# A change to a kernel

A Trainium2 kernel in raw Bass. Each change is traced through the code before it is run; then its result is given, and at the end why.

## The inputs

From the reference program:

~~~python
D_MODEL = 1024
BATCH = 1
SEQ = 512
DEPTH = 1
HEAD_DIM = 64
A_HEADS = 8
A_Q_RANK = 256
A_V_LATENT = 128
IDX_HEADS = 8
IDX_DIM = 64
B_HEADS = 8
D_FF = 2816
MAX_TOPK = 256
Q_BLOCK = 128
ROPE_THETA = 10000.0
EPS = 1e-6
A_WIDTH = A_HEADS * HEAD_DIM
B_WIDTH = B_HEADS * HEAD_DIM
IN_SPLITS = (A_Q_RANK, HEAD_DIM, A_V_LATENT, IDX_DIM, IDX_HEADS,
             B_WIDTH, B_WIDTH, B_WIDTH, D_MODEL, D_MODEL)
IN_COLS = sum(IN_SPLITS)
RET_HEADS = 8
RET_DK = 64
RET_DV = 128
DN_HEADS = 8
DN_DK = 128
DN_DV = 128
CHUNK = 128
SHORT_CONV = 4
FFN_CONV = 3
ROPE_BASE = 10000.0
GN_EPS = 1e-5
RET_QK = RET_HEADS * RET_DK
RET_V = RET_HEADS * RET_DV
DN_QK = DN_HEADS * DN_DK
DN_V = DN_HEADS * DN_DV
SPLITS = (RET_QK, RET_QK, RET_V, RET_V, DN_QK, DN_QK, DN_V, DN_V, DN_HEADS, DN_HEADS, D_MODEL, D_MODEL)
D_IN = sum(SPLITS)
DN_CONV_CH = 2 * DN_QK + DN_V
_drawn_inputs = setup_inputs
def setup_inputs(seed=0):
    out = dict(first_inputs(seed))
    for name, value in second_inputs(seed + 1).items():
        if name != "x":
            out[name + "_2"] = value
    return out
def setup_inputs(seed=0):
    import zlib
    import numpy as np
    out = dict(_drawn_inputs(seed))
    spreads = {}
    factors = {'g_ffn1': 3.939,
     'g_mix': 3.41,
     'g_cq': 6.108,
     'g_q_a': 8.0,
     'g_k_a': 8.0,
     'g_ffn2': 5.961,
     'ret_norm_g_2': 31.368,
     'dn_norm_g_2': 34.552,
     'ffn_conv_b_2': 64.0,
     'g_mix_2': 4.381,
     'g_ffn_2': 8.0}
    for name, (base, spread) in spreads.items():
        noise = np.random.default_rng([zlib.crc32(name.encode()), seed]).standard_normal(out[name].shape)
        drawn = base * np.exp(spread * noise) if base else spread * noise
        out[name] = __import__('jax').numpy.asarray(drawn.astype(out[name].dtype))
    for name, factor in factors.items():
        out[name] = (out[name] * factor).astype(out[name].dtype)
    return out
~~~

## The kernel

This version passes the check below. Parts that the changes do not touch are left out, as marked.

~~~python
import functools
import itertools
import math
import numpy as np
import concourse.bass as bass
from concourse import mybir
F32 = mybir.dt.float32
F32R = mybir.dt.float32r
I32 = mybir.dt.int32
ALU = mybir.AluOpType
ACT = mybir.ActivationFunctionType
AX = mybir.AxisListType
P = 128
T = 512
# ... lines 15 to 24 left out
TAKEN = -3e38
TOPK = min(256, T // 4)
# ... lines 27 to 32 left out
def two_blocks_kernel(nc, A, out):
# ... lines 34 to 61 left out
    rstat = at("rstat", [P, 64])
# ... lines 63 to 65 left out
    PS = nc.alloc_psum_tensor("PS", [P, 8, 512], F32)
# ... lines 67 to 87 left out
    def dve_link(ins):
        count["d"] += 1
        ins.then_inc(dve_step, 1)
        nc.vector.wait_ge(dve_step, count["d"])
# ... lines 92 to 125 left out
    def early_act(act, stage):
        for s in range(2):
            act.wait_ge(e_in[s], 32 * (EARLY.index(stage) + 1))
            act.activation(wh[:, s, EH], raw[:, s, EH], ACT.Copy).then_inc(e_hi, 1)
    def early_pool(pool, stage):
        for s in range(2):
            pool.wait_ge(e_hi, 2 * EARLY.index(stage) + s + 1)
            pool.tensor_tensor(wl[:, s, EH], raw[:, s, EH], wh[:, s, EH].bitcast(F32), ALU.subtract).then_inc(e_lo, 1)
    def await_early(pe, stage):
        pe.wait_ge(e_lo, 2 * EARLY.index(stage) + 2)
# ... lines 136 to 259 left out
    def angles_dve(dve):
# ... lines 261 to 266 left out
        dve_link(dve.tensor_scalar(turn[:, :, :], ang[:, :, :], 1 / TWO_PI, magic, ALU.mult, ALU.add))
# ... lines 268 to 271 left out
        for c in (c1, c2, c3):
            dve_link(dve.scalar_tensor_tensor(ang[:, :, :], turn[:, :, :], -c, ang[:, :, :], ALU.mult, ALU.add))
        lim = float(np.nextafter(np.float32(math.pi), np.float32(0)))
        dve_link(dve.tensor_scalar(turn[:, :, :], ang[:, :, :], math.pi / 2, None, ALU.add))
        dve_link(dve.tensor_scalar(over[:, :, :], turn[:, :, :], math.pi, -TWO_PI, ALU.is_gt, ALU.mult))
        dve_link(dve.tensor_tensor(turn[:, :, :], turn[:, :, :], over[:, :, :], ALU.add))
# ... lines 278 to 294 left out
    def norm_act(act, n, g, u, cols):
# ... lines 296 to 298 left out
        for k in range(KD):
            act.wait_ge(x_ready, KD * n + k + 1)
            act.activation(h_hi[:, k, :], xT[:, k, :], ACT.Copy, scale=gain(g, k)).then_inc(hi_ready, 1)
# ... lines 302 to 310 left out
        if cols:
            act.activation(rcol, PS[:, 6, 0:4], ACT.Sqrt, bias=eps_c, scale=1.0 / D)
        act.activation(rstd, PS[:, 7, :], ACT.Sqrt, bias=eps_c, scale=1.0 / D).then_inc(sd_ready, 1)
# ... lines 314 to 324 left out
    def norm_dve(dve, n, g, cols):
        sq, acc, rstd = nscr[n][:, 0:2, :], nscr[n][:, 2, :], nscr[n][:, 3, :]
        for k in range(1, KD):
# ... lines 328 to 330 left out
            dve.tensor_tensor(acc, sq[:, 0, :] if k == 1 else acc, sq[:, k % 2, :], ALU.add).then_inc(sq_used, 1)
        dve.wait_ge(sd_ready, n + 1)
        if cols:
            dve.reciprocal(rcol, rcol).then_inc(rcol_set, 1)
        dve_link(dve.reciprocal(rstd, rstd))
# ... lines 336 to 470 left out
    def taps(dve, j):
# ... lines 472 to 474 left out
        for m, c in tiles:
            ins = dve.tensor_scalar(taps_out[:, m, :], taps_in[:, m, :], col(3, c), col(3, c + 44), ALU.mult, ALU.add)
        ins.then_inc(tap_a, 1)
        dve.wait_ge(tap_a, j + 1)
        for m, c in tiles:
            ins = dve.scalar_tensor_tensor(taps_out[:, m, 1:T], taps_in[:, m, 0:T - 1], col(2, c + 44),
                                           taps_out[:, m, 1:T], ALU.mult, ALU.add)
        ins.then_inc(tap_b, 1)
        dve.wait_ge(tap_b, j + 1)
        for m, c in tiles:
            ins = dve.scalar_tensor_tensor(taps_out[:, m, 2:T], taps_in[:, m, 0:T - 2], col(2, c),
                                           taps_out[:, m, 2:T], ALU.mult, ALU.add)
# ... lines 487 to 500 left out
    def down_act(act, stage, steps, before=None):
# ... lines 502 to 552 left out
    def residual(dve, stage, order, steps, scale, m):
# ... lines 554 to 557 left out
        dve.scalar_tensor_tensor(xT[:, m, :], PS[:, m, :], scale, xT[:, m, :], ALU.mult, ALU.add).then_inc(x_ready, 1)
    def down_dve(dve, stage, order, steps, scale, g):
        for m in range(KD + 4):
            if m < KD:
                residual(dve, stage, order, steps, scale, m)
# ... lines 563 to 565 left out
    PER = 64
# ... lines 567 to 576 left out
    lg, pr, pT = stack(R1, ("lg", [P, 2, T], F32), ("pr", [P, 3, T], F32), ("pT", [P, NT, 512], F32))
    soff = [None, 0, 2 * P, 5 * P, 9 * P]
    score, lgi = stack(Y_A, ("score", [P, soff[4]], F32), ("lgi", [P, 2, T], F32))
    pn, qaT, qiT, kaT, kiT, wuv, gq, gk, lower, negtri, negone = stack(
        R3, ("pn", [P, NT, 512], F32), ("qaT", [P, 4, T], F32), ("qiT", [P, 4, T], F32), ("kaT", [P, T], F32),
        ("kiT", [P, T], F32), ("wuv", [P, 8, 64], F32), ("gq", [P, 64], F32), ("gk", [P, 64], F32),
        ("lower", [P, P], F32), ("negtri", [P, P], F32), ("negone", [P, P], F32))
    drop = at("drop", [P, soff[4]], offset=R3 + 16384)
# ... lines 585 to 600 left out
    def by_act(name):
        return m1_act, M1_ACT.index(name) + 1
    b_z, b_ln, b_sp, b_spm, b_acc, b_exp, b_am, b_pv, b_hi, b_lo = (
        sem("b_" + s) for s in "z ln sp spm acc exp am pv hi lo".split())
    a_dot, a_relu, a_causal, a_lg, a_lgm, a_exp, a_pr, a_pT, a_pTev, lat_T, wv_mm, a_o, a_yhi, a_ylo = (
        sem("a_" + s) for s in "dot relu causal lg lgm exp pr pT pTev latT wv o yhi ylo".split())
# ... lines 607 to 615 left out
    def rotate(link, src, dst, heads, cs, sn):
# ... lines 617 to 627 left out
        return v.tensor_tensor(dst[:, :, :, 32:64], a, b, ALU.add)
# ... lines 629 to 652 left out
    def fill(pe, n):
        for _ in range(n):
# ... lines 655 to 659 left out
            if k == 0:
# ... lines 661 to 666 left out
                if j == GATES + 1:
                    pe.wait_ge(a_lg, 8 * NT)
# ... lines 669 to 699 left out
    def merge1_sp(sp):
# ... lines 701 to 722 left out
        sp.wait_ge(a_lg, 8 * NT)
# ... lines 724 to 744 left out
    def mid1_pool(pool):
        pool.wait_ge(x_ready, KD * 2)
        pool.memset(negone[:, :], -1.0)
        pool_link(pool.memset(lower[:, :], 0.0))
        pool.affine_select(out=negtri[:, :], in_=negone[:, :], compare_op=ALU.is_ge, fill=0.0, base=0,
                           pattern=[[-1, P]], channel_multiplier=1)
        pool.affine_select(out=lower[:, :], in_=lower[:, :], compare_op=ALU.is_ge, fill=NEG, base=0,
# ... lines 752 to 764 left out
        for i in range(1, NT):
            pool.wait_ge(a_rused, 8 * i)
            d = score[:, soff[i] + i * P:soff[i + 1]]
# ... lines 768 to 770 left out
        for p in range(4):
# ... lines 772 to 774 left out
            for h in (2 * p, 2 * p + 1):
                pool.wait_ge(b_exp, h + 1)
# ... lines 777 to 788 left out
    def fold_gain(pool, wg, fold, w, n, g):
        pool.memset(wg[:, :, n:32], 0.0)
        pool_link(pool.tensor_tensor(fold[:, :], ident[:, 0:32], ident[:, 32:64], ALU.add))
        for c in (64, 96):
            pool_link(pool.tensor_tensor(fold[:, :], fold[:, :], ident[:, c:c + 32], ALU.add))
# ... lines 794 to 867 left out
    def index_pe(pe):
        n = 0
        for i in range(1, NT):
            for h in range(8):
                r = PER * (h % 2)
                if n >= 3:
                    pe.wait_ge(a_relu, n - 2)
                nc.tensor.matmul(PS[:, dot_bank(n), 0:(i + 1) * P], qiT[r:r + PER, h // 2, i * P:(i + 1) * P],
                                 kiT[r:r + PER, 0:(i + 1) * P], start=True, stop=True).then_inc(a_dot, 1)
                if n % 2 and 5 <= n <= 19:
                    fill(pe, 1)
                n += 1
    def index_act(act):
        n = 0
        act.wait_ge(w_used, u1 + 10)
        for i in range(1, NT):
            for h in range(8):
                act.wait_ge(a_dot, n + 1)
                if n >= 2:
                    act.wait_ge(a_rused, n - 1)
                act.activation(lgi[:, n % 2, 0:(i + 1) * P], PS[:, dot_bank(n), 0:(i + 1) * P], ACT.Relu).then_inc(a_relu, 1)
                if n % 3 == 2 and 8 <= n <= 17:
                    t = n // 3 - 2
                    ins = act.activation(vb[:, t, :], PS[:, t, :], ACT.Copy)
                    if t == 3:
                        ins.then_inc(m1_act, 1)
                if n == 21:
                    gate_copy(act, act_copy, 0)
                n += 1
    def index_dve(dve):
        n = 0
        for i in range(1, NT):
            s = score[:, soff[i]:soff[i + 1]]
            for h in range(8):
                dve.wait_ge(a_relu, n + 1)
                w = widx[:, i, h:h + 1]
                if h == 0:
                    ins = dve.tensor_scalar(s, lgi[:, n % 2, 0:(i + 1) * P], w, None, ALU.mult)
                else:
                    dve.wait_ge(a_rused, n)
                    ins = dve.scalar_tensor_tensor(s, lgi[:, n % 2, 0:(i + 1) * P], w, s, ALU.mult, ALU.add)
                ins.then_inc(a_rused, 1)
                n += 1
    def topk_round(dve, n):
        i = 1 + n // (TOPK // 8)
        s = score[:, soff[i]:soff[i + 1]]
        if n % (TOPK // 8) == 0:
            dve.wait_ge(a_causal, i)
        dve_link(dve.max(rstat[:, 40:48], s))
        dve_link(dve.match_replace(s, rstat[:, 40:48], s, TAKEN))
        if (n + 1) % (TOPK // 8) == 0:
            dve_link(dve.tensor_scalar(drop[:, soff[i]:soff[i + 1]], s, -1e38, NEG, ALU.is_ge, ALU.mult))
    def scores_of(h):
        b = 3 * (h % 2)
        return PS[:, b:b + 3, :].rearrange("p a c -> p (a c)")[:, 0:SPAN]
    def pair_scores(pe, p, left, right, done):
        for j in range(NT):
            for h in (2 * p, 2 * p + 1):
                r = PER * (h % 2)
                ins = nc.tensor.matmul(scores_of(h)[:, off[j]:off[j] + wid[j]], left[r:r + PER, p, j * P:(j + 1) * P],
                                       right[r:r + PER, p, j * P:T], start=j < NT - 1, stop=False, skip_group_check=True)
        ins.then_inc(done, 1)
    def stick_pe(pe):
        fill(pe, AHEAD)
        pe.wait_ge(a_relu, 8 * (NT - 1))
        pe.wait_ge(*by_act("vb"))
        pe.wait_ge(qb_set, 1)
        for p in range(4):
            if p:
                pe.wait_ge(b_exp, 2 * p)
            pair_scores(pe, p, kbT, qbT, b_z)
            fill(pe, STICK[0])
            if p:
                stick_out(pe, p - 1)
            fill(pe, STICK[1])
            for h in (2 * p, 2 * p + 1):
                z = scores_of(h)
                pe.wait_ge(b_spm, h + 1)
                for j in range(NT):
                    for i in range(j, NT):
                        c = off[j] + (i - j) * P
                        ins = nc.tensor.matmul(z[:, c:c + wid[i]], negtri[:, :] if i == j else negone[:, :],
                                               stick[:, h % 3, off[i]:off[i] + wid[i]], start=False, stop=i == NT - 1,
# ... lines 951 to 956 stand in the diff
        pe.wait_ge(b_am, 2 * p + 2)
        if p:
            pe.wait_ge(b_lo, p)
        for j in range(NT):
            for h in (2 * p, 2 * p + 1):
                r = PER * (h % 2)
                ins = nc.tensor.matmul(PS[r:r + PER, 6, j * P:T], vb[:, j, h * PER:(h + 1) * PER],
                                       stick[:, h % 3, off[j]:off[j] + wid[j]], start=j == 0, stop=j == NT - 1,
                                       skip_group_check=True)
        ins.then_inc(b_pv, 1)
    def stick_act(act):
        rounds(act, um + 1, 1)
        for p in range(4):
            act.wait_ge(b_z, p + 1)
            for h in (2 * p, 2 * p + 1):
                e = stick[:, h % 3, :]
                if p and h % 2:
                    stick_hi(act, p - 1)
                act_link(act.activation(e, scores_of(h), ACT.Abs))
                act_link(act.activation(e, e, ACT.Exp, scale=-1.0))
                act.activation(e, e, ACT.Ln, bias=one_c).then_inc(b_ln, 1)
            for h in (2 * p, 2 * p + 1):
                act.wait_ge(b_acc, h + 1)
                act.activation(stick[:, h % 3, :], scores_of(h), ACT.Exp).then_inc(b_exp, 1)
# ... lines 981 to 986 stand in the diff
    def stick_hi(act, p):
        act.wait_ge(b_pv, p + 1)
        act.activation(yb_hi[:, p, :], PS[:, 6, :], ACT.Copy).then_inc(b_hi, 1)
    def stick_dve(dve):
        share = 3 * (TOPK // 8) // 4
        late = 3
        def softplus(h):
            e = stick[:, h % 3, :]
            dve.wait_ge(b_ln, h + 1)
            dve.scalar_tensor_tensor(e, scores_of(h), 0.0, e, ALU.max, ALU.add).then_inc(b_sp, 1)
        def low(p):
            dve.wait_ge(b_hi, p + 1)
            dve.tensor_tensor(yb_lo[:, p, :], PS[:, 6, :], yb_hi[:, p, :].bitcast(F32), ALU.subtract).then_inc(b_lo, 1)
        for p in range(4):
            gate_copy(dve, dve.tensor_copy, 2 * p + 1)
            softplus(2 * p)
            for n in range(late):
                topk_round(dve, p * share + n)
            softplus(2 * p + 1)
            if p:
# ... lines 1007 to 1026 stand in the diff
                quad = n // 4 - 1
                tiles_seen = quad // 2 + 1
                pe.wait_ge(a_pTev, quad + 1)
                pe.wait_ge(a_ylo, quad) if quad else pe.wait_ge(b_lo, 4)
                for pair in range(2):
                    for j in range(tiles_seen):
                        for h in (2 * pair, 2 * pair + 1):
                            r, v = PER * (h % 2), (4 * (quad % 2) + h) * PER
                            ins = nc.tensor.matmul(PS[r:r + 64, 6, pair * P:(pair + 1) * P], pn[:, j, v:v + PER],
                                                   pT[:, j, h * P:(h + 1) * P], start=j == 0, stop=j == tiles_seen - 1,
                                                   skip_group_check=True)
                ins.then_inc(a_o, 1)
            if 0 <= n < GS:
                i, h = n // 8, n % 8
                pe.wait_ge(a_pr, n + 1)
                for j in range(i + 1):
                    ins = pe.transpose(PS[:, 2 + j, (h % 4) * P:(h % 4 + 1) * P], pr[:, n % 3, j * P:(j + 1) * P], ident[:, :])
                ins.then_inc(a_pT, 1)
# ... lines 1045 to 1059 stand in the diff
                if n >= 4:
                    act.wait_ge(a_o, n // 4)
                act.activation(pT[:, 0:n // 8 + 1, :], PS[:, 2:3 + n // 8, :], ACT.Copy).then_inc(a_pTev, 1)
            if n >= 5 and n % 4 == 1:
                quad = n // 4 - 1
                act.wait_ge(a_o, quad + 1)
                act.activation(quad_of_y(ya_hi, quad), PS[:, 6, 0:256].rearrange("p (a b) -> p a b", a=2),
                               ACT.Copy).then_inc(a_yhi, 1)
# ... lines 1068 to 1094 stand in the diff
                for m in (1, 2, 3):
                    branch_b(dve, m)
            if n >= 5 and n % 4 == 1:
                quad = n // 4 - 1
                if quad == 0:
                    dve.wait_ge(fl_out[0], 16 * 5)
                    dve.wait_ge(fl_out[1], 16 * 5)
                dve.wait_ge(a_yhi, quad + 1)
                dve.tensor_tensor(quad_of_y(ya_lo, quad), PS[:, 6, 0:256].rearrange("p (a b) -> p a b", a=2),
                                  quad_of_y(ya_hi, quad).bitcast(F32), ALU.subtract).then_inc(a_ylo, 1)
    kd = work[:, 2048:3072].rearrange("p (t c) -> p t c", t=NT)
    def mid1_act(act):
        act.wait_ge(x_ready, KD * 2)
        act.dma_start(gq[:, :], A['g_q_a'][0].partition_broadcast(P)).then_inc(m1_dma, 16)
        act.dma_start(gk[:, :], A['g_k_a'][0].partition_broadcast(P)).then_inc(m1_dma, 16)
        act.dma_start(wuv[:, :, :], A['w_uv_a'][0].rearrange("h c d -> c h d")).then_inc(wuv_in, 16)
        rounds(act, u1 + 3, 1)
        act.wait_ge(w_used, u1 + 2)
        act.wait_ge(rcol_set, 1)
        for t in range(NT):
            ins = act.activation(pn[:, t, :], PS[:, t, :], ACT.Copy, scale=rcol[:, t:t + 1])
        ins.then_inc(m1_act, 1)
        act.wait_ge(m1_sd, 1)
        act.activation(stat[:, 0:8], stat[:, 0:8], ACT.Sqrt).then_inc(m1_sd, 1)
        rounds(act, u1 + 4, 1, 1024)
        act.wait_ge(wi_mm, 1)
        act.activation(wiT, PS[:, 3, :], ACT.Copy).then_inc(m1_act, 1)
        act.wait_ge(cq_T, 1)
        for k in range(2):
            ins = act.activation(cq_hi[:, k, :], PS[:, k, :], ACT.Copy, scale=gain(G_CQ, k))
        ins.then_inc(m1_act, 1)
        for k in range(4):
            scaled_high(act, 1, k, u1)
        act.wait_ge(w_used, u1 + 4)
        for m in range(4):
            act.activation(qbT[:, m, :], PS[:, 4 + m, :], ACT.Copy, scale=PER ** -0.5).then_inc(m1_act, 1)
        act.wait_ge(kd_T, 1)
        act.activation(kaT[:, :], PS[:, 2, :], ACT.Copy)
        act.activation(kiT[:, :], PS[:, 3, :], ACT.Copy).then_inc(m1_act, 1)
        rounds(act, u1 + 5, 1, 1024)
        act.wait_ge(k_in, 32)
        act.activation(wh[:, 0, EH], raw[:, 0, EH], ACT.Copy).then_inc(k_hi, 1)
        for k in (4, 5):
            scaled_high(act, 1, k, u1)
        rounds(act, u1 + 6, 1, 1024)
        act.wait_ge(w_used, u1 + 5)
        act.activation(work[:, 0:2048].rearrange("p (t c) -> p t c", t=NT), PS[:, 4:8, :], ACT.Square)
        act.activation(qn[:, :, :], PS[:, 4:8, :], ACT.Copy).then_inc(m1_act, 1)
        for k in (6, 7):
            scaled_high(act, 1, k, u1)
        rounds(act, u1 + 7, 1)
        act.wait_ge(m1_sd, 3)
        act.activation(stat[:, 8:40], stat[:, 8:40], ACT.Sqrt).then_inc(m1_sd, 1)
        rounds(act, u1 + 8, 1)
        act.wait_ge(lat_T, 1)
        act.activation(latT[:, :], PS[:, 0, :], ACT.Copy).then_inc(m1_act, 1)
        for t in range(NT):
            act.wait_ge(wv_mm, t + 1)
            act.activation(pn[:, t, :], PS[:, t, :], ACT.Copy).then_inc(m1_act, 1)
        act.wait_ge(w_used, u1 + 8)
        act.activation(kbT[:, :, :], PS[:, 4:8, :], ACT.Copy).then_inc(m1_act, 1)
        rounds(act, u1 + 9, 1)
        act.wait_ge(qi_T, 1)
        act.activation(qiT[:, :, :], PS[:, 4:8, :], ACT.Copy).then_inc(m1_act, 1)
        rounds(act, um, 1)
        act.wait_ge(qa_T, 1)
        act.activation(qaT[:, :, :], PS[:, 4:8, :], ACT.Copy, scale=PER ** -0.5).then_inc(m1_act, 1)
    def mid1_dve(dve):
        dve.wait_ge(*by_act("pn"))
        sqs = work[:, 0:1280].rearrange("p (t c) -> p t c", t=NT)
        dve_link(dve.tensor_tensor(sqs, pn[:, :, 0:320], pn[:, :, 0:320], ALU.mult))
        dve.tensor_reduce(stat[:, 0:4], sqs[:, :, 0:256], AX.X, ALU.add)
        dve_link(dve.tensor_reduce(stat[:, 4:8], sqs[:, :, 256:320], AX.X, ALU.add))
        dve.tensor_scalar(stat[:, 0:4], stat[:, 0:4], 1 / 256, EPS, ALU.mult, ALU.add)
        dve.tensor_scalar(stat[:, 4:8], stat[:, 4:8], 1 / 64, EPS, ALU.mult, ALU.add).then_inc(m1_sd, 1)
        dve.wait_ge(m1_sd, 2)
        dve_link(dve.reciprocal(stat[:, 0:8], stat[:, 0:8]))
        dve.tensor_tensor(pn[:, :, 0:256], pn[:, :, 0:256], stat[:, 0:4].unsqueeze(2).to_broadcast([P, NT, 256]),
                          ALU.mult).then_inc(cqn_set, 1)
        dve_link(dve.tensor_tensor(pn[:, :, 256:320], pn[:, :, 256:320],
# ... lines 1175 to 1194 left out
        dve_link(dve.tensor_reduce(stat[:, 8:40], work[:, 0:2048].rearrange("p (a b) -> p a b", b=64), AX.X, ALU.add))
        dve.tensor_scalar(stat[:, 8:40], stat[:, 8:40], 1 / 64, EPS, ALU.mult, ALU.add).then_inc(m1_sd, 1)
# ... lines 1197 to 1203 left out
        dve_link(dve.reciprocal(stat[:, 8:40], stat[:, 8:40]))
# ... lines 1205 to 1233 left out
    def merge1_dve(dve):
        for m in range(4, KD):
            branch_b(dve, m)
        for m in range(KD + 1):
            if m < KD:
# ... lines 1239 to 1243 left out
                dve.tensor_tensor(sig_a[:, m, :], sig_a[:, m, :], sig_b[:, m, :], ALU.add).then_inc(g_sum, 1)
# ... lines 1245 to 1335 left out
    def ret_pool(pool):
# ... lines 1337 to 1358 left out
        for m in [level[b] for b in (1, 2, 4, 8, 16, 32)] + [level1T]:
            ins = pool.tensor_tensor(m[:, 0:64], m[:, 0:64], m[:, 64:P], ALU.add)
        pool_link(ins)
        pool_link(pool.tensor_tensor(ident_c[:, :], ident[:, 0:64], ident[:, 64:P], ALU.add))
# ... lines 1363 to 1428 left out
    def ret_scores(pe, p):
        for j in range(NT):
            for h in (2 * p, 2 * p + 1):
                r = PER * (h % 2)
                ins = nc.tensor.matmul(scores_of(h)[:, off[j]:off[j] + wid[j]], rkT[r:r + PER, p, j * P:(j + 1) * P],
                                       rqT[r:r + PER, p, j * P:T], start=True, stop=True)
# ... lines 1435 to 1440 left out
    def ret_act(act):
# ... lines 1442 to 1456 left out
        for k in range(4):
            act.wait_ge(rk_T, k + 1)
            act.activation(rkT[:, k, :], PS[:, 4 + k, :], ACT.Copy, scale=PER ** -0.5).then_inc(rk_ev, 1)
# ... lines 1460 to 1469 left out
        act_link(act.activation(kdf, kdf, ACT.Exp, scale=-1.0))
        act.activation(kdf, kdf, ACT.Ln, bias=one_c)
        act.activation(alog, alog, ACT.Exp).then_inc(p_ln, 1)
# ... lines 1473 to 1476 left out
        for p in range(4):
# ... lines 1478 to 1487 left out
            if p == 1:
                act.wait_ge(p_Gn, 1)
                act.activation(bG, Gn, ACT.Exp)
                act.activation(dlast, dlast, ACT.Exp)
                act.activation(kdf, kdf, ACT.Exp).then_inc(p_eG, 1)
# ... lines 1493 to 1495 left out
    def ret_decay(act, h):
        if h >= 2:
            act.wait_ge(r_sT, h - 1)
        act.activation(dec[:, h % 2, :], diff[:, :], ACT.Exp, scale=loggam[h]).then_inc(r_dec, 1)
# ... lines 1500 to 1505 left out
    def ret_dve(dve):
# ... lines 1507 to 1527 left out
        dve.tensor_tensor(Gn, ba[:, :, 8:16], dtb.unsqueeze(1).to_broadcast([P, NT, 8]), ALU.add).then_inc(p_sp, 1)
        dve.wait_ge(p_ln, 1)
        dve_link(dve.scalar_tensor_tensor(gl, Gn, 0.0, kdf, ALU.max, ALU.add))
# ... lines 1531 to 1563 left out
    def ret_stats(h):
        st6 = rstat[:, 0:24].rearrange("p (c s) -> p c s", c=NT)
        return st6, rstat[:, 24 + 8 * (h % 2):32 + 8 * (h % 2)].rearrange("p (c s) -> p c s", c=NT)
    def ret_moments(dve, h):
# ... lines 1568 to 1575 left out
        dve.tensor_scalar(stat[:, 32:36], mv[:, :, 1:2].rearrange("p c s -> p (c s)"), GN_EPS, None, ALU.add).then_inc(r_var, 1)
    def ret_normed(dve, h):
        st6, mv = ret_stats(h)
        dve.wait_ge(r_sd, h + 1)
        dve_link(dve.reciprocal(stat[:, 32:36], stat[:, 32:36]))
# ... lines 1581 to 1678 left out
    def merge2b_dve(dve):
# ... lines 1680 to 1684 left out
        for n in range(2):
# ... lines 1686 to 1689 left out
            for m in range(4 * n, 4 * n + 5):
                if m < 4 * n + 4:
                    dve.wait_ge(g_mul, MUL1 + 2 + m + 1)
                    dve.tensor_tensor(sig_d[:, m, :], sig_d[:, m, :], M1[:, m, :], ALU.add).then_inc(g_sum, 1)
# ... lines 1694 to 1703 left out
    ssq, rk2, rk = rstat[:, 0:16], rstat[:, 16:24], rstat[:, 24:32]
    rate, krate, obias, oss = (rstat[:, 32 + 8 * j:40 + 8 * j] for j in range(4))
# ... lines 1706 to 1715 left out
    d_X, d_Xm, d_TU, d_Um, d_wS, d_vn, d_kv, d_S = (sem("dn_" + x) for x in "X Xm TU Um wS vn kv S".split())
    def await_point(eng, who, pp, name):
        eng.wait_ge(passed[who], len(POINTS[who]) * pp + POINTS[who].index(name) + 1)
# ... lines 1719 to 1959 left out
    def delta_act(act):
        for pp in range(4):
# ... lines 1962 to 1974 left out
            at_point(act.activation(wX, PS[:, 4:6, :], ACT.Exp), "act")
            await_point(act, "dve", pp, "eD")
            at_point(act.activation(wE, wE, ACT.Exp, scale=-1.0), "act")
# ... lines 1978 to 2011 left out
    def conv_taps(dve, pp, lo, hi, src):
        def tap_of(back):
            for a in range(lo, hi):
# ... lines 2015 to 2018 left out
                else:
                    ins = dve.scalar_tensor_tensor(cv[:, a, back:T], src[:, a - lo, 0:T - back], tap, cv[:, a, back:T],
                                                   ALU.mult, ALU.add)
# ... lines 2022 to 2032 left out
    def delta_dve(dve):
        tt = nc.vector.tensor_tensor
        for pp in range(4):
# ... lines 2036 to 2041 left out
            at_point(dve.tensor_scalar(ssq.rearrange("p (g c) -> p g c", g=4),
                                       PS[:, 1, :].rearrange("p (c g s) -> p g c s", g=4, s=32)[:, :, :, 0], EPS, None, ALU.add),
                     "dve")
            await_point(dve, "dve", pp, "ss")
            dve_link(dve.reciprocal(rk2, ssq[:, 8:16]))
# ... lines 2047 to 2070 left out
            def start_block(dst, src, mask, half):
# ... lines 2072 to 2076 left out
                return tt(blocks(dst), blocks(dst), ident_c[:, :].unsqueeze(1).to_broadcast([P, 2 * NT, 64]), ALU.add)
# ... lines 2078 to 2115 left out
            for c in range(NT):
# ... lines 2117 to 2120 left out
                if c < NT - 1:
                    for e in range(2):
# ... lines 2123 to 2125 left out
                        else:
                            h = 2 * pp + e
                            ins = dve.scalar_tensor_tensor(Sst[:, e, :], Sst[:, e, :], dlast[:, c, h:h + 1], PS[:, 6 + e, P:2 * P],
                                                           ALU.mult, ALU.add)
                        ins.then_inc(d_S, 1)
            await_point(dve, "act", pp, "osq")
            dve_link(dve.tensor_reduce(oss, chunks(wE), AX.X, ALU.add))
            at_point(dve.scalar_tensor_tensor(oss, oss, 1 / P, obias, ALU.mult, ALU.add), "dve")
            await_point(dve, "act", pp, "osd")
            dve_link(dve.reciprocal(oss, oss))
# ... lines 2136 to 2147 left out
    mean_sq, biased = rstat[:, 0:8], rstat[:, 8:12]
# ... lines 2149 to 2190 left out
    def final_act(act):
        act.activation(stat[:, 63:64], eps_c, ACT.Sqrt)
        for t in range(NT):
            for c in range(2):
                act.wait_ge(dn_done, BANKS_DONE + 2 * t + c + 1)
                act.activation(sq_out[:, c, :], PS[:, 2 * t + c, :], ACT.Square, scale=D ** -0.5,
                               accum_out=mean_sq[:, 2 * t + c:2 * t + c + 1]).then_inc(sq_ready, 1)
            act.wait_ge(sq_ready, SQ + 2 * t + 2)
            act.wait_ge(ss_ready, 5 + t + 1)
            act.activation(rcol[:, t:t + 1], mean_sq[:, 2 * t + 1:2 * t + 2], ACT.Sqrt, bias=biased[:, t:t + 1]).then_inc(sd_ready, 1)
        act.wait_ge(rcol_set, 2 + NT)
        act.activation(outn[:, 3, 0:SHARE], PS[:, 6, 0:SHARE], ACT.Copy, scale=rcol[:, 3:4]).then_inc(hf_ready, 1)
# ... lines 2203 to 2206 left out
    def final_dve(dve):
# ... lines 2208 to 2212 left out
        for t in range(NT):
            dve.wait_ge(sq_ready, SQ + 2 * t + 1)
            dve.tensor_scalar(biased[:, t:t + 1], mean_sq[:, 2 * t:2 * t + 1], EPS, None, ALU.add).then_inc(ss_ready, 1)
            dve.wait_ge(sd_ready, 5 + t + 1)
            dve.reciprocal(rcol[:, t:t + 1], rcol[:, t:t + 1]).then_inc(rcol_set, 1)
# ... lines 2218 to 2361 left out
~~~

## The check

Each version is built for the chip and then run in the instruction-level simulator with its race detector on. The run must end, and the outputs must be finite and agree with the reference within bounds. A version can fail by a data race, a semaphore race, a deadlock, NaN or inf, wrong values, a read of memory that it has not written, or a refusal by the build. The simulator fills memory that was never written with NaN and refuses most reads of bytes that still belong to an earlier tile. The race detector takes semaphore waits and drains, with what follows from them, as order. Queue order serves between TensorE's matmuls and transposes, except in the row-tile case below; on another engine it does not order a compute instruction's write after an earlier compute instruction's read, whatever the distance. It also counts as data races, when nothing orders them, two engines on one PSUM bank and 32-partition quadrant, reads included; two matmuls from different row tiles of one tiling mode into one bank and quadrant; and two Pool instructions in which different Q7 cores both read or both write the same 16 partitions, the cores being counted from each operand's start partition. A wait on an engine's compute instruction covers its earlier compute instructions. Most reads of SBUF or PSUM bytes last written under another tensor's name are refused, padding included.

## Change 1, to the kernel above

~~~diff
--- before.py
+++ after.py
@@ -951,6 +951,8 @@
                                                skip_group_check=True)
                 ins.then_inc(b_acc, 1)
                 fill(pe, STICK[2 + h % 2])
+        pe.wait_ge(b_exp, 8)
+        couple_logits(pe, 0)
         fill(pe, LATE)
         stick_out(pe, 3)
     def stick_out(pe, p):
@@ -981,6 +983,8 @@
                 if h % 2 == 0:
                     gate_copy(act, act_copy, 2 * p + 2)
             rounds(act, um + 2 + p, 1)
+        sparse_exp(act, 0)
+        sparse_exp(act, 1)
         gate_copy(act, act_copy, 9)
         stick_hi(act, 3)
         rounds(act, um + 6, 1)
@@ -1007,20 +1011,25 @@
                 low(p - 1)
             for n in range(late, share):
                 topk_round(dve, p * share + n)
+                if p == 3 and n == share - 4:
+                    sparse_max(dve, 0)
+                    sparse_max(dve, 1)
+        sparse_scale(dve, 0)
+        sparse_scale(dve, 1)
         low(3)
     LAG, GS = 2, 8 * NT
+    def couple_logits(pe, g):
+        i, S = g // 8, (g // 8 + 1) * P
+        for h in (g % 8, g % 8 + 1):
+            r = PER * (h % 2)
+            nc.tensor.matmul(PS[:, h % 2, 0:S], qaT[r:r + PER, h // 2, i * P:(i + 1) * P],
+                             kaT[r:r + PER, 0:S], start=True, stop=True).then_inc(a_lgm, 1)
     def sparse_pe(pe):
-        pe.wait_ge(b_exp, 8)
         for g in range(GS + LAG + 3):
             if g < GS:
-                if g % 2 == 0:
-                    i, S = g // 8, (g // 8 + 1) * P
-                    if g:
-                        pe.wait_ge(a_lg, g)
-                    for h in (g % 8, g % 8 + 1):
-                        r = PER * (h % 2)
-                        nc.tensor.matmul(PS[:, h % 2, 0:S], qaT[r:r + PER, h // 2, i * P:(i + 1) * P],
-                                         kaT[r:r + PER, 0:S], start=True, stop=True).then_inc(a_lgm, 1)
+                if g and g % 2 == 0:
+                    pe.wait_ge(a_lg, g)
+                    couple_logits(pe, g)
             fill(pe, SPARSE[g])
             n = g - LAG
             if n >= 4 and n % 4 == 0:
@@ -1045,15 +1054,17 @@
     def quad_of_y(y, quad):
         i, pair = quad // 2, 2 * (quad % 2)
         return y[:, pair:pair + 2, i * P:(i + 1) * P]
+    def sparse_exp(act, g):
+        S = (g // 8 + 1) * P
+        act.wait_ge(a_lg, g + 1)
+        if g >= 3:
+            act.wait_ge(a_pT, g - 2)
+        act.activation(pr[:, g % 3, 0:S], lg[:, g % 2, 0:S], ACT.Exp, bias=rstat[:, 32 + g % 2:33 + g % 2],
+                       accum_out=rstat[:, 48 + g % 3:49 + g % 3]).then_inc(a_exp, 1)
     def sparse_act(act):
         for g in range(GS + LAG + 3):
-            if g < GS:
-                S = (g // 8 + 1) * P
-                act.wait_ge(a_lg, g + 1)
-                if g >= 3:
-                    act.wait_ge(a_pT, g - 2)
-                act.activation(pr[:, g % 3, 0:S], lg[:, g % 2, 0:S], ACT.Exp, bias=rstat[:, 32 + g % 2:33 + g % 2],
-                               accum_out=rstat[:, 48 + g % 3:49 + g % 3]).then_inc(a_exp, 1)
+            if 2 <= g < GS:
+                sparse_exp(act, g)
             n = g - LAG
             if 0 <= n < GS and n % 4 == 3:
                 act.wait_ge(a_pT, n + 1)
@@ -1068,27 +1079,31 @@
             gate_out(act, 1 + g)
             if g in (GS, GS + 1):
                 gate_sigmoid(act, g - GS, sig_b)
+    def sparse_scale(dve, n):
+        S = (n // 8 + 1) * P
+        dve.wait_ge(a_exp, n + 1)
+        if n:
+            dve.wait_ge(a_pr, n)
+        dve_link(dve.reciprocal(rstat[:, 38:39], rstat[:, 48 + n % 3:49 + n % 3]))
+        dve.tensor_scalar(pr[:, n % 3, 0:S], pr[:, n % 3, 0:S], rstat[:, 38:39], None, ALU.mult).then_inc(a_pr, 1)
+    def sparse_max(dve, g):
+        i = g // 8
+        S = (i + 1) * P
+        chosen = drop[:, soff[i]:soff[i + 1]] if i else lower[:, :]
+        dve.wait_ge(a_lgm, g + 1)
+        if g >= 2:
+            dve.wait_ge(a_exp, g - 1)
+        dve_link(dve.tensor_tensor_reduce(out=lg[:, g % 2, 0:S], in0=PS[:, g % 2, 0:S], in1=chosen, scale=1.0,
+                                          scalar=TAKEN, op0=ALU.add, op1=ALU.max, accum_out=rstat[:, 52 + g % 2:53 + g % 2]))
+        dve.tensor_scalar(rstat[:, 32 + g % 2:33 + g % 2], rstat[:, 52 + g % 2:53 + g % 2], -1.0, None,
+                          ALU.mult).then_inc(a_lg, 1)
     def sparse_dve(dve):
         for g in range(GS + LAG + 3):
             n = g - LAG
-            if 0 <= n < GS:
-                S = (n // 8 + 1) * P
-                dve.wait_ge(a_exp, n + 1)
-                if n:
-                    dve.wait_ge(a_pr, n)
-                dve_link(dve.reciprocal(rstat[:, 38:39], rstat[:, 48 + n % 3:49 + n % 3]))
-                dve.tensor_scalar(pr[:, n % 3, 0:S], pr[:, n % 3, 0:S], rstat[:, 38:39], None, ALU.mult).then_inc(a_pr, 1)
-            if g < GS:
-                i = g // 8
-                S = (i + 1) * P
-                chosen = drop[:, soff[i]:soff[i + 1]] if i else lower[:, :]
-                dve.wait_ge(a_lgm, g + 1)
-                if g >= 2:
-                    dve.wait_ge(a_exp, g - 1)
-                dve_link(dve.tensor_tensor_reduce(out=lg[:, g % 2, 0:S], in0=PS[:, g % 2, 0:S], in1=chosen, scale=1.0,
-                                                  scalar=TAKEN, op0=ALU.add, op1=ALU.max, accum_out=rstat[:, 52 + g % 2:53 + g % 2]))
-                dve.tensor_scalar(rstat[:, 32 + g % 2:33 + g % 2], rstat[:, 52 + g % 2:53 + g % 2], -1.0, None,
-                                  ALU.mult).then_inc(a_lg, 1)
+            if 2 <= n < GS:
+                sparse_scale(dve, n)
+            if 2 <= g < GS:
+                sparse_max(dve, g)
             if n == GS:
                 branch_b(dve, 0)
             if n == GS + 1:
~~~

### Trace

1. Hunks in order.
 - `stick_pe`: `b_exp` 8 wait and `couple_logits(pe, 0)` placed before `fill(pe, LATE)`; PSUM banks 0 and 1, `qaT`, `kaT`, `a_lgm`.
 - `stick_act`: `sparse_exp` 0 and 1 before `gate_copy(act, act_copy, 9)`; `lg`, `pr`, `rstat`, `a_lg`, `a_exp`.
 - `stick_dve`: `sparse_max` 0 and 1 inside the last top-k share, `sparse_scale` 0 and 1 before `low(3)`.
 - `sparse_pe`: couple 0 removed, couples from g = 2 kept; the `b_exp` wait removed.
 - `sparse_act`: exps from g = 2, body moved to a helper.
 - `sparse_dve`: scales from n = 2, maxima from g = 2, bodies moved to helpers.

2. PSUM for the early couple. `scores_of(h)` uses `b = 3 * (h % 2)`: head 6 holds banks 0 to 2, head 7 banks 3 to 5. The couple writes bank 0 for h = 0 and bank 1 for h = 1. Is head 6 still being read? Its last reader is the ACT `Exp` that increments `b_exp` to 7. The DVE softplus read fed `b_sp`, and the accumulating matmuls then waited on `b_spm`. The wait `b_exp` 8 covers both heads. The operands start at partitions 0 and 64, so these are two row tiles, but they go to two different banks. `stick_out(3)` writes bank 6. No bank conflict appears among these.

3. Operands of the couple. `qaT` is written by ACT in `mid1_act`, `kaT` earlier there. `stick_pe` waits `by_act("vb")`, and the `vb` increment comes in `index_act`, behind all of `mid1_act` on ACT. A wait on an engine's compute instruction covers its earlier compute instructions, so both are set. `drop` sits at R3+16384: `pn` takes 8192 bytes and `qaT` 8192, so it starts where `qiT` starts. It needs 1152 × 4 = 4608 bytes and ends inside `qiT`'s 8192, leaving `qaT` and `kaT` (R3+24576) untouched by the top-k rounds that now run beside the couple.

4. DVE position. `TOPK` = min(256, 128) = 128, so 16 rounds per tile and `share` = 12. For p = 3, `n == share - 4` is n = 8, inside `range(3, 12)`, so it occurs once. By then `softplus(6)`, `softplus(7)` and `low(2)` are issued. `sparse_max(0)` waits `a_lgm` 1. Can PE reach it? PE needs `b_exp` 8; ACT needs `b_acc` 8; that needs `b_spm` 8, which follows head 7's softplus, already issued. `low(2)` needs `b_hi` 3 and so `b_pv` 3; `stick_out(2)` in p = 3 needs `b_lo` 2, given by `low(1)` in p = 2. None of this needs anything behind `sparse_max(0)` on DVE. Closed.

5. ACT position. `sparse_exp(0)` waits `a_lg` 1 from `sparse_max(0)`. Exps 6 and 7 are before it, and so is `rounds(act, um + 5, 1)`. If that round waits for a weight slot freed in `fill(pe, LATE)`, PE still gets there, since the couple needs only `b_exp` 8. DVE's `sparse_scale(0)` waits `a_exp` 1, then `low(3)` waits `b_hi` 4, which follows `stick_hi(3)` and `b_pv` 4. `stick_out(3)` needs `b_lo` 3, which is `low(2)`, and `b_am` 8 from Pool after `b_exp` 8. No printed cycle.

6. Does a filler before the couple need `gate_copy` 9? The fill after head 7's `b_acc`, `fill(pe, STICK[2 + h % 2])`, precedes the couple. If it needed copy 9, PE would wait on ACT, ACT on `a_lg`, DVE on `a_lgm`. The copies run 1 to 8 over the four pairs, with 9 after them and `LATE` still to fill. Lines 629 to 666 and the fill constants are left out, so this cannot be closed; the even pacing points to copy 9 belonging to `LATE`.

7. Counts. `a_lgm` reaches 2 in the early couple. In `sparse_pe`, g = 2 waits `a_lg` 2 and issues heads 2 and 3, giving 4. The last couple is g = 30, giving 32. Maxima 0 and 1 early plus 2 to 31 give `a_lg` 32, matching `8 * NT` in `fill` and `merge1_sp`. Exps give `a_exp` 32, scales `a_pr` 32. At g = 4 in `sparse_dve`, `sparse_scale(2)` waits `a_exp` 3 and `a_pr` 2, then `sparse_max(4)` waits `a_exp` 3. At g = 33 only scale 31 runs.

8. Slot reuse. `lg[:, 0]` and `rstat` columns 32 and 52 are rewritten by `sparse_max(2)` after `a_exp` 1. That exp waited `a_lg` 1, so the DVE read of column 52 is complete too. `pr` slot 0 is rewritten by exp 3 after `a_pT` 1, whose transpose waited `a_pr` 1. Column 38 is rewritten after `a_pr` n, and each reciprocal has a `dve_link`. PE overwrites bank 0 at g = 2 after `a_lg` 2, when both maxima have read.

9. Does top-k disturb the early maximum? `topk_round` uses `rstat[:, 40:48]`; the sparse work uses 32, 33, 38, 48 to 50, 52 and 53, all disjoint. `sparse_max(0)` and `(1)` take `lower`, as i = 0, not the unfinished `drop`. `lower` is built in `mid1_pool` ahead of the Pool loop over i = 1 to 3 that touches `score`; the increment of `a_causal` is in left-out lines, but `topk_round` waits it before the mask is needed. The operands are one PSUM and one SBUF tensor for the reduce, within the Trainium skill's limit of one PSUM tensor input for VectorE.

10. The removed `b_exp` wait in `sparse_pe`. The first transpose writes bank 2 after `a_pr` 1, and PE already passed `b_exp` 8 earlier in its own stream. Bank 6 output still waits `b_lo` 4 at quad 0.

11. Lifetime of R1. `lg` takes 4096 bytes and `pr` 6144. Formerly both were first written after `b_pv` 4, since DVE stood behind `low(3)`. Now `lg` may be written while `stick_out(3)` has yet to read `stick` and `vb`, and while `fill(pe, LATE)` reads its operands. Is any of those in R1? `lgi` and `score` are in Y_A, and `kaT`, `qaT` and `lower` in R3. The placement of `stick` and `vb` is left out, so this stays open. No printed line puts a live buffer there.

12. Weighing. Every printed count, bank and slot closes. The riskiest new access is DVE's early write of `lg`, whose slot order is closed by the `a_lgm` and `a_exp` waits, its region not being visible. The couple into banks 0 and 1 is closed by `pe.wait_ge(b_exp, 8)`. Remaining risks are an R1 overlap (race) and a filler that needs gate copy 9 (deadlock), neither shown. The forecast is a pass.

Verdict before the run: it passes the check (chance of passing: 74 in 100).

### Result

The version passed the check.

## Why change 1 passed

A near version read memory that it had not written, or went out of bounds:

~~~text
RuntimeError: Attempt to read data for sbuf tensor score_94 (id: 51) accessed memory that's potentially conflicting with
  - ya_hi_83 (line 42, 
~~~

From that version to this one:

~~~diff
--- before.py
+++ after.py
@@ -1010,7 +1010,7 @@
             if p:
                 low(p - 1)
-            for n in range(late, share if p < 3 else share - HELD):
+            for n in range(late, share):
                 topk_round(dve, p * share + n)
-                if p == 3 and n == share - HELD - 3:
+                if p == 3 and n == share - 4:
                     sparse_max(dve, 0)
                     sparse_max(dve, 1)
@@ -1019,5 +1019,4 @@
         low(3)
     LAG, GS = 2, 8 * NT
-    HELD, HELD_AT = 2, (9, 13)
     def couple_logits(pe, g):
         i, S = g // 8, (g // 8 + 1) * P
@@ -1106,6 +1105,4 @@
             if 2 <= g < GS:
                 sparse_max(dve, g)
-            if g in HELD_AT:
-                topk_round(dve, 3 * (TOPK // 8) - HELD + HELD_AT.index(g))
             if n == GS:
                 branch_b(dve, 0)
~~~

The tightest place is the life of `score`. The near version's message names a read of `score` refused because of `ya_hi`, so the two share bytes; the placement of `ya_hi` is not printed. The rule, most reads of bytes last written under another tensor's name are refused, comes from the check.

The near version held rounds 46 and 47 and issued them in `sparse_dve` at g = 9 and g = 13. DVE passes `dve.wait_ge(a_yhi, quad + 1)` for quad 1 at g = 11 (n = 9), so ACT's second `ya_hi` write is complete before the round held to g = 13 reads `s`.

Here `for n in range(late, share)` issues the last 9 of the 12 rounds of p = 3, rounds 39 to 47, so round 47 precedes `low(3)` on DVE. Each round ends in `dve_link`. `low(3)` brings `b_lo` to 4; PE's first output product has `pe.wait_ge(b_lo, 4)`, then increments `a_o`, and ACT waits `a_o` 1 before writing `ya_hi`. Every read of `score` by a top-k round is therefore over before that write.

The early couple is safe for a separate reason: `pe.wait_ge(b_exp, 8)` follows the last reads of banks 0 to 5 as stick scores.

On a chip. No chip run of this version is shown, and a pass in the simulator leaves that open.

The trace in hindsight. The forecast was right. Steps 2, 4, 5 and 7 carry it: bank release, the reachable early maximum, no printed cycle, totals of 32. The main lifetime was not traced: step 9 treats the rounds only for `rstat` and `drop`, never for `score` against `ya_hi`; step 10 cites `b_lo` 4 for bank 6 alone, though it also protects `score`. Steps 6 and 11 rest on left-out lines, step 6 adding a guess about copy 9, and step 9 partly on left-out lines for `a_causal`. The simulator pass settles, for that run, the deadlock doubt of step 6 and the R1 overlap doubt of step 11.

To carry over. When work on one engine is moved across a phase boundary, find the last read of each buffer whose bytes a later tensor reuses, and follow the wait chain from that read to the first write under the new name.
